# A change to a kernel

A Trainium2 kernel in raw Bass. Each change is traced through the code before it is run; then its result is given, and at the end why.

## The inputs

From the reference program:

~~~python
D_MODEL = 1024
BATCH = 1
SEQ = 512
DEPTH = 2
HEAD_DIM = 64
ROPE_THETA = 10000.0
Q_BLOCK = 128
A_HEADS = 8
A_KV_HEADS = 2
A_WINDOW = 128
B_HEADS = 4
IDX_HEADS = 4
IDX_DIM = 64
IDX_TOPK_MAX = 256
IDX_W_SCALE = (IDX_HEADS * IDX_DIM) ** -0.5
C_HEADS = 4
C_NOPE = 64
C_ROPE = 32
C_V = 64
C_Q_RANK = 256
C_KV_RANK = 128
A_Q = A_HEADS * HEAD_DIM
A_KV = A_KV_HEADS * HEAD_DIM
B_Q = B_HEADS * HEAD_DIM
B_KV = HEAD_DIM
IDX_Q = IDX_HEADS * IDX_DIM
IN_SPLITS = (A_Q, A_KV, A_KV, B_Q, B_KV, B_KV, IDX_Q, IDX_DIM, IDX_HEADS, C_Q_RANK, C_KV_RANK, C_ROPE)
IN_COLS = A_Q + 2 * A_KV + B_Q + 2 * B_KV + IDX_Q + IDX_DIM + IDX_HEADS + C_Q_RANK + C_KV_RANK + C_ROPE
MIX_WIDTH = A_HEADS * HEAD_DIM + B_HEADS * HEAD_DIM + C_HEADS * C_V
N_EXPERTS = 16
N_GROUPS = 4
EXPERTS_PER_GROUP = N_EXPERTS // N_GROUPS
TOP_K = 2
D_EXPERT = 256
DEEPNORM_ALPHA = (2 * DEPTH) ** 0.25
DEEPNORM_BETA = (8 * DEPTH) ** -0.25
LN_EPS = 1e-5
RMS_EPS = 1e-6
N_A_LAYERS = DEPTH // 2
def setup_inputs(seed=0):
    out = dict(first_inputs(seed))
    for name, value in second_inputs(seed + 1).items():
        if name != "x":
            out[name + "_2"] = value
    return out
def setup_inputs(seed=0):
    import zlib
    import numpy as np
    out = dict(_drawn_inputs(seed))
    spreads = {}
    factors = {'attn_sinks': 6.903, 'c_q_norm_g': 8.0, 'c_kv_norm_g': 8.0}
    for name, (base, spread) in spreads.items():
        noise = np.random.default_rng([zlib.crc32(name.encode()), seed]).standard_normal(out[name].shape)
        drawn = base * np.exp(spread * noise) if base else spread * noise
        out[name] = __import__('jax').numpy.asarray(drawn.astype(out[name].dtype))
    for name, factor in factors.items():
        out[name] = (out[name] * factor).astype(out[name].dtype)
    return out
~~~

## The kernel

This version passes the check below. Parts that the changes do not touch are left out, as marked.

~~~python
from contextlib import ExitStack
import numpy as np
import concourse.bass as bass
from concourse import mybir
F32, F32R, I32 = mybir.dt.float32, mybir.dt.float32r, mybir.dt.int32
ALU = mybir.AluOpType
ACT = mybir.ActivationFunctionType
AX = mybir.AxisListType
P, T, D, L = 128, 512, 1024, 2
KD = D // P
NT = T // P
HD = 64
ALPHA = float((2 * L) ** 0.25)
LN_EPS, RMS_EPS = 1e-5, 1e-6
TOPK = 128
# ... lines 16 to 19 left out
MASKED = -1.0e30
CAUSAL = -1.0e38
TAKEN = -3.0e38
J_ROPE, N_ROPE, J_UP, J_OUT, N_JOBS = 6, 11, 17, 18, 18 + 8
A_ROPE, A_UP, A_OUT, A_ROUTER, A_MOE, N_ACC = 6, 17, 25, 33, 34, 42
UNITS = 64
# ... lines 26 to 38 left out
BATCHES = 12
TWO_PI = (6.28125, 0.0019350051879882812, 3.019916050561733e-07)
PI_BELOW = 3.1415925
def build_program(nc, a, out):
    keys_dram = [nc.dram_tensor(f"keys_scratch_{n}", (P, KD * T), F32R, kind="Internal").ap() for n in ("hi", "lo")]
    with ExitStack() as ctx:
        cursor = [(nc.sbuf_base + 63) // 64 * 64]
        def sb(name, shape, dt=F32):
# ... lines 47 to 49 left out
            assert cursor[0] <= nc.sbuf_usable_end, name
# ... lines 51 to 59 left out
        xs_lo = sb("xs_lo", [P, KD, T], F32R)
# ... lines 61 to 74 left out
        ident, ones = sb("ident", [P, P]), sb("ones", [P, 1])
        pick = sb("pick", [P, 64])
        small = sb("small", [P, 64])
        ngain = sb("ngain", [P, 13, KD])
# ... lines 79 to 94 left out
        maskb = sb("mask_b", [P, NT, T])
        rl = sb("index_relu", [P, 2, T])
        prob, probt = sb("prob", [P, 4, T]), sb("prob_t", [P, 2, T])
# ... lines 98 to 100 left out
        rows_o = sb("rows_o", [P, 2, T])
# ... lines 102 to 169 left out
        ps = ctx.enter_context(nc.psum_tensor("ps", [P, 8, T], F32))
        STAT, RB, MB, CENTRE = 2, 3, 4, 0
        sem = lambda name: ctx.enter_context(nc.semaphore(name))
# ... lines 173 to 193 left out
        s_full, masked, p_exp, p_norm = sem("s_full"), sem("masked"), sem("p_exp"), sem("p_norm")
        pt_full, pt_copied = sem("pt_full"), sem("pt_copied")
        o_full, o_hi_done, o_split = sem("o_full"), sem("o_hi_done"), sem("o_split")
        sink_in, sink_done, rows_ready = sem("sink_in"), sem("sink_done"), sem("rows_ready")
        ot_full, ot_hi_done, ot_split = sem("o_turned_full"), sem("o_turned_hi_done"), sem("o_turned_split")
# ... lines 199 to 228 left out
        NORM = {n: 6 + i for i, n in enumerate(
            ["ffn0", "ffn0_out", "pool", "pool_out", "ffn1", "ffn1_out", "ffn2", "ffn2_out",
             "dilated", "dilated_out", "ffn3", "ffn3_out"])}
# ... lines 232 to 234 left out
        GAIN = {"ffn0": 0, "ffn0_out": 1, "pool": 2, "pool_out": 3, "ffn1": 4, "ffn1_out": 5, "ffn2": 6,
                "ffn2_out": 7, "dilated": 8, "dilated_out": 9, "ffn3": 10, "ffn3_out": 11, "keys": 12}
        COPIES = 12
        def batches():
            for qt in range(NT):
                k0 = max(qt - 1, 0)
                yield dict(sinks=True, tiles=slice(0, 4), at=qt * P, units=[
                    dict(q=heads[64 * h:64 * h + 64, t, qt * P:qt * P + P],
                         keys=[(heads[64 * h:64 * h + 64, 4, k0 * P:qt * P + P], 0)],
                         W=(qt - k0 + 1) * P, mask=mask_a[:, (0 if qt else P):2 * P], scale=0.125,
                         sink=4 * h + t, col=4 * h + t, o=P * t + 64 * h,
                         v=[va[:, b, 64 * h:64 * h + 64] for b in range(k0, qt + 1)]) for t in range(4) for h in range(2)])
            for qt in range(NT):
                yield dict(sinks=False, tiles=slice(6, 8), at=qt * P, units=[
                    dict(q=qc[0:96, h, qt * P:qt * P + P], keys=[(kc[0:96, h, 0:qt * P + P], 0)],
                         W=(qt + 1) * P, mask=mask_c[:, (3 - qt) * P:T], scale=96 ** -0.5, sink=None, col=h, o=64 * h,
                         v=[vc[:, b, 64 * h:64 * h + 64] for b in range(qt + 1)]) for h in range(4)])
            for qt in range(NT):
                yield dict(sinks=False, tiles=slice(4, 6), at=qt * P, units=[
                    dict(q=heads[64 * (h % 2):64 * (h % 2) + 64, 5 + h // 2, qt * P:qt * P + P],
                         keys=[(heads[64 * (h % 2):64 * (h % 2) + 64, 7, 0:qt * P + P], 0)],
                         W=(qt + 1) * P, mask=maskb[:, qt, 0:(qt + 1) * P], scale=0.125, sink=None, col=h, o=64 * h,
                         v=[vb[:, b, 0:64] for b in range(qt + 1)]) for h in range(4)])
        def units_d(e):
            for c in range(4):
                cols = slice(c * P, c * P + P)
                for h in range(2):
                    r = slice(64 * h, 64 * h + 64)
                    yield dict(q=[dq[r, g, cols] for g in range(3)],
                               keys=[(dq[r, 3, :], 0), (dq[r, 4, cols], T), (dq[r, 5, cols], T + P)],
                               W=T + 2 * P, mask=c, scale=0.125, sink=None,
                               v=[dv[:, b, 3 * P * e + g * P + 64 * h:3 * P * e + g * P + 64 * h + 64]
                                  for b, g in ((0, 0), (1, 0), (2, 0), (3, 0), (c, 1), (c, 2))],
                               row=64 * h, at=c * P)
        def by_class(t, ordered=False):
            return t.rearrange("p (c i) -> p c i", c=4) if ordered else t.rearrange("p (i c) -> p c i", c=4)
        def key_place(m):
            if m in KEY_TILES[0]:
                return tuple(t[:, :, :].rearrange("p a (k t) -> p (a k) t", t=T)[:, m, :] for t in (w2_hi, w2_lo))
            return hs_hi[:, GK - KD + m, :], hs_lo[:, GK - KD + m, :]
        def norm_tile(m):
            return (tmp, rot)[m // 2 % 2][:, m % 2, :]
        BA, UD = list(batches()), [list(units_d(e)) for e in range(2)]
# ... lines 278 to 284 stand in the diff
            return ps[:, b:b + 2, :].rearrange("p b t -> p (b t)")
        turned_bank = ps[:, D_T:D_T + 2, :].rearrange("p b t -> p (b t)")
        def wide_out(pair):
            return ps[:, D_O[pair % 2], 0:P]
        KEY_TILES = [(0, 1, 2), (3, 4, 5), (6, 7)]
        waited = sem("waited")
        def hold(eng, sem_, value):
            eng.wait_ge(sem_, value)
            eng.sem_inc(waited, 1)
        block = ctx.enter_context(nc.Block())
        @block.sync
        def _(sp):
            def load(jp, s, n, src):
                sp.wait_ge(w_split, 2 * jp + s + 1)
                sp.dma_start(stage[:, s, 0:n], src).then_inc(w_landed[s], 16)
            for s in range(2):
                half = slice(s * KD // 2, (s + 1) * KD // 2)
                sp.dma_start(x[:, half, :].rearrange("p k t -> p (k t)"),
                             a["xT"][:, half.start * T:half.stop * T]).then_inc(x_landed[s], 16)
                load(0, s, W_FULL, a["w_in"][4 + FIRST[s][1]])
            for dst, src in ((flat(tabs), a["tab"]), (tabc[:, :], a["tabc"]),
                             (mask_a[:, :], a["mask_a"]), (mask_c[:, :], a["mask_c"]), (tri[:, :], a["tri"]),
                             (ident[:, :], a["ident"]), (wr[:, :], a["w_router"]),
                             (rbias[:, :].rearrange("p (a n) -> p a n", a=1), a["rbias"].partition_broadcast(P)), (flat(ngain), a["ngain"])):
# ... lines 309 to 365 left out
            for name in SECOND:
# ... lines 367 to 377 left out
                elif name == "pool":
# ... lines 379 to 406 left out
        def _(pool):
# ... lines 408 to 451 left out
            for name in ("ffn0_out", "pool", "pool_out", "ffn1", "ffn1_out", "ffn2"):
# ... lines 453 to 460 left out
            add_up(SQ["ffn2_out"])
# ... lines 462 to 467 left out
            for name in ("dilated_out", "ffn3", "ffn3_out"):
                add_up(SQ[name])
        @block.tensor
        def _(pe):
# ... lines 472 to 478 left out
            def first_tile(fill, outs):
# ... lines 480 to 484 left out
                for o, hi, _ in outs:
                    pe.matmul(o, hi, xs_lo[:, 0, :], start=False, stop=False)
            def first_pair(jp, ap, fill, banks, meanwhile=None):
                for s in range(2):
                    begin(jp, s, ap, s)
                for k in range(KD):
# ... lines 491 to 496 left out
                    for s in range(2):
                        last = three(ps[:, banks[s], :], w_hi[:, s, k * P:k * P + P], w_lo[:, s, k * P:k * P + P],
                                     xs_hi[:, k, :], xs_lo[:, k, :], k == 0, k == KD - 1)
                        if k == KD - 1:
                            last.then_inc(acc_full, 1)
            def first_four(jp, ap, fill, M3=P, meanwhile=None):
# ... lines 503 to 505 left out
                for k in range(KD):
# ... lines 507 to 513 left out
                    for q, M in enumerate((P, P, P, M3)):
                        at = slice(k * M, k * M + M)
                        last = three(ps[0:M, FOUR_BANKS[q], :], FOUR_HI[q][:, at], FOUR_LO[q][:, at],
                                     xs_hi[:, k, :], xs_lo[:, k, :], k == 0, k == KD - 1)
# ... lines 518 to 530 left out
            def turn(n, b, N, bank):
                pe.wait_ge(v_evacuated, n + 1)
                for t in range(NT):
                    last = pe.transpose(ps[:, bank, t * N:t * N + N], rot[0:N, b, t * P:t * P + P], ident[0:N, 0:N])
# ... lines 535 to 561 left out
            def spread_mean(n, b):
                pe.wait_ge(mean_ready, n + 1)
                for q in range(NT):
                    last = pe.matmul(ps[:, b, q * P:q * P + P], small[:, 8 + q:9 + q].to_broadcast([P, P]), ident[:, :],
# ... lines 566 to 580 left out
            def keep_clock(n, b=7, w=NT):
                for _ in range(n):
                    pe.matmul(ps[:, b, 0:w * P], ident[:, :], ident[:, :].unsqueeze(1).to_broadcast([P, w, P]), start=True, stop=True)
# ... lines 584 to 590 left out
            def centred(m, b):
                pe.matmul(ps[:, b, :], ident[:, :], x[:, m, :], start=True, stop=False)
                for q in range(NT):
                    last = pe.matmul(ps[:, b, q * P:q * P + P], small[:, 8 + q:9 + q].to_broadcast([P, P]), ident[:, :],
                                     start=False, stop=q == NT - 1)
                last.then_inc(mean_out, 1)
            def spread(n, banks):
                pe.wait_ge(rstd_ready, n + 1)
                for i, b in enumerate(banks):
                    for q in range(NT):
                        last = pe.matmul(ps[:, b, q * P:q * P + P],
                                         small[:, 4 * i + q:4 * i + q + 1].to_broadcast([P, P]), ident[:, :],
                                         start=True, stop=True)
                last.then_inc(rb_full, 1)
            def scores(un, n, banks):
                b = banks[n % len(banks)]
                q = un["q"] if isinstance(un["q"], list) else [un["q"]]
                for i, (k, at) in enumerate(un["keys"]):
                    w = k.shape[-1]
                    last = pe.matmul(ps[:, b + at // T, at % T:at % T + w], q[i], k, start=True, stop=True)
                last.then_inc(s_full, 1)
            def transposes(un, n, probs, bank, ring):
                for i in range(un["W"] // P):
                    last = pe.transpose(ps[:, bank + i // 4, (i % 4) * P:(i % 4) * P + P], probs[:, n % ring, i * P:i * P + P],
                                        ident[:, :])
                last.then_inc(pt_full, 1)
            def attend(l):
                c0, N = l * UNITS, len(UN)
                def mix(n):
                    un = UN[n]
# ... lines 621 to 627 stand in the diff
                                         start=i == 0, stop=i == nb - 1)
                    last.then_inc(o_full, 1)
# ... lines 630 to 657 stand in the diff
                    both = [U[2 * p], U[2 * p + 1]]
                    for i in range(3):
                        for h in range(2):
                            k, at = both[h]["keys"][i]
                            o = wide_scores(h)[:, at:at + k.shape[-1]]
                            last = pe.matmul(o, both[h]["q"][i], k, start=True, stop=True)
                            if i == 2:
                                last.then_inc(s_full, 1)
                def turned(n):
                    pe.wait_ge(p_norm, d0 + n + 1)
                    if n >= 1:
                        pe.wait_ge(pt_copied, c0 + n)
                    for i in range(6):
                        last = pe.transpose(turned_bank[:, i * P:i * P + P], dprob[n % 4][:, i * P:i * P + P], ident[:, :])
                    last.then_inc(pt_full, 1)
                def pair_mix(p):
                    pe.wait_ge(pt_copied, c0 + 2 * p + 2)
# ... lines 675 to 683 left out
                for p in range(-1, N + 1):
                    if 0 <= p < N:
# ... lines 686 to 688 left out
                    if 0 <= p < N:
                        turned(2 * p + 1)
                    if p + 2 < N:
                        pe.wait_ge(masked, c0 + 2 * (p + 1) + 2)
                        pair_scores(p + 2)
            def moe(l, c):
# ... lines 695 to 705 left out
                for k in range(4, KD):
                    for t in range(NT):
                        last = pe.transpose(ps[:, 4 + t, (k % 4) * P:(k % 4) * P + P], x[:, k, t * P:t * P + P], ident[:, :])
# ... lines 709 to 733 left out
                for t in range(NT):
                    last = pe.matmul(ps[:, 3, t * P:t * P + P], rt[:, 7, 40 + t:41 + t].to_broadcast([P, P]), ident[:, :],
# ... lines 736 to 738 left out
                for i in range(NTILES):
                    last = pe.transpose(ps[:, 2, i * E:i * E + E], gt2[:, i * P:i * P + P], ident[0:E, 0:E])
# ... lines 741 to 749 left out
                def turn_h(st):
                    pe.wait_ge(h_done, st0 + st + 1)
                    for f in range(2):
                        last = pe.transpose(ps[:, 2 + st % 2, f * P:f * P + P], h_slot[:, st % 2, f * P:f * P + P], ident[:, :])
# ... lines 754 to 801 left out
            for l in range(L):
                j, c = l * JL, l * AL
                def index_scores(n):
                    qt, h = IX[n]
# ... lines 806 to 813 left out
                    pe.matmul(ps[:, 6 + n % 2, 0:(qt + 1) * P], heads[r, 8 + h // 2, qt * P:qt * P + P],
                              heads[r, 10, 0:(qt + 1) * P], start=True, stop=True).then_inc(ix_full, 1)
                if l == 0:
                    for s in range(2):
                        job(j, s, c, s, xs_hi, xs_lo, waits=(xs_ready, 0))
                else:
                    first_four(j, c, 2 * l, M3=68)
                for i in range(2 if l == 0 else 4, 17):
                    late = {2: 2, 3: 2}.get(i // 2, 0) if l > 0 else 0
                    job(j + i // 2, i % 2, c + i // 2 - late, i % 2, xs_hi, xs_lo, M={"kr": 64, "vb": 68}.get(FIRST[i][0], P),
# ... lines 824 to 865 left out
                def mixed(k):
                    if k == 0:
                        pe.wait_ge(ot_split, l * BATCHES + 8)
                    if k == 4:
                        hold(pe, ot_split, l * BATCHES + BATCHES)
                with_stats(l * 16, lambda m: job(j + 9 + m // 2, m % 2, c + 12 + (m + 1) // 2, 1 - m % 2, xs_hi, xs_lo,
# ... lines 872 to 880 left out
                def rows(k):
                    for t in range(NT):
                        last = pe.transpose(ps[:, 4 + t, (k % 4) * P:(k % 4) * P + P], x[:, k, t * P:t * P + P], ident[:, :])
# ... lines 884 to 886 left out
                for k in range(KD):
# ... lines 888 to 891 left out
                    last = three(ps[0:E, 1, :], wr_hi[:, k * E:k * E + E], wr_lo[:, k * E:k * E + E],
                                 xs_hi[:, k, :], xs_lo[:, k, :], k == 0, k == KD - 1)
# ... lines 894 to 903 left out
                for t in range(NT):
                    last = pe.transpose(ps[:, STAT, t * E:t * E + E], gates_t[:, t * P:t * P + P], ident[0:E, 0:E])
# ... lines 906 to 911 left out
            def first_jobs(name, j, c, hi=xs_hi, lo=xs_lo):
# ... lines 913 to 924 left out
            def dense(name):
                j, c, n = JS[name], AS[name], int(name[3])
                first_jobs(name, j, c)
                for g in range(2):
                    with pe.Fori(4 - 4 * g, GK) as i:
                        for s in range(2):
                            job(j + 15 * g + i, s, c + 15 * g + i, s, xs_hi, xs_lo)
# ... lines 932 to 944 left out
            def pooling():
                j, c = JS["pool"], AS["pool"]
                first_jobs("pool", j, c)
                with pe.Fori(2, 4) as i:
                    for s in range(2):
                        job(j + i, s, c + i, s, xs_hi, xs_lo)
# ... lines 951 to 954 left out
                with_stats(SQ["pool_out"], lambda m: job(j + 8 + m // 2, m % 2, c + 8 + m // 2, m % 2, xs_hi, xs_lo,
# ... lines 956 to 960 left out
            def dilated():
                j, c = JS["dilated"], AS["dilated"]
                def two_pairs(p2):
                    n_rope, n_unit, n_v = L * N_ROPE + p2 * 12, L * UNITS + p2 * 16, p2 * 6
                    for e in range(2):
# ... lines 966 to 968 left out
                        for i in range(6):
                            hi, lo = (xs_hi, xs_lo) if i < 3 else (ks_hi, ks_lo)
# ... lines 971 to 976 left out
                            elif p2 + e > 0 or i > 1:
# ... lines 978 to 1006 left out
        def _(act):
# ... lines 1008 to 1021 left out
            def take_x(name):
                for m in range(KD):
# ... lines 1024 to 1027 left out
                    nc.scalar.activation(hi, t, ACT.Identity, scale=ngain[:, GAIN[name], m:m + 1]).then_inc(xs_hi_done, 1)
# ... lines 1029 to 1031 left out
            def layer_norm(f, g):
                for m in range(KD):
                    act.wait_ge(tile_ready, 8 * f + m + 1)
                    for o in (x[:, m, :], xs_hi[:, m, :]):
                        last = nc.scalar.activation(o, norm_tile(m), ACT.Identity, bias=lng[:, g + 1, m:m + 1],
                                                    scale=lng[:, g, m:m + 1])
                    last.then_inc(xs_hi_done, 1)
            def last_layer_norm():
                f = 2 * L
                for m in range(KD):
                    act.wait_ge(tile_ready, 8 * f + m + 1)
                    nc.scalar.activation(x[:, m, :], norm_tile(m), ACT.Identity, bias=lng[:, 3, m:m + 1], scale=lng[:, 2, m:m + 1])
                    nc.scalar.activation(xs_hi[:, m, :], norm_tile(m), ACT.Identity, bias=lng_f[:, 1, m:m + 1],
                                         scale=lng_f[:, 0, m:m + 1]).then_inc(xs_hi_done, 1)
# ... lines 1046 to 1052 left out
            def attend(l):
                c0, N = l * UNITS, len(UN)
                def exps(n):
                    un = UN[n]
                    B, i, b = un["B"], un["col"], n % S_RING
                    act.wait_ge(masked, c0 + n + 1)
                    if n == 0 or UN[n - 1]["last"]:
                        if B >= 2:
                            act.wait_ge(rows_ready, l * BATCHES + B - 1)
                    nc.scalar.activation(prob[:, b, 0:un["W"]], prob[:, b, 0:un["W"]], ACT.Exp, bias=nmax[:, B % 2, i:i + 1],
                                         scale=-1.0, accum_out=sums_a[:, B % 2, i:i + 1]).then_inc(p_exp, 1)
                    if un["last"] and BA[B]["sinks"]:
                        act.wait_ge(sink_in, l * NT + B + 1)
                        nc.scalar.activation(sink_e[:, B % 2, :], sink_e[:, B % 2, :], ACT.Exp).then_inc(sink_done, 1)
                for n in range(2):
                    exps(n)
                for n in range(N + 6):
                    if n + 2 < N:
                        exps(n + 2)
                    if n < N:
                        W = UN[n]["W"]
                        act.wait_ge(pt_full, c0 + n + 1)
# ... lines 1075 to 1087 stand in the diff
                def exps(n):
                    b = n % 4
                    act.wait_ge(masked, c0 + n + 1)
                    nc.scalar.activation(dprob[b], dprob[b], ACT.Exp, bias=col[:, b, 0:1],
                                         scale=-1.0, accum_out=col[:, b, 1:2]).then_inc(p_exp, 1)
                def turned(n):
                    act.wait_ge(pt_full, c0 + n + 1)
                    if n >= 4:
                        act.wait_ge(o_full, o0 + n // 2 - 1)
                    copy(dprobt[n % 4], turned_bank[:, 0:768]).then_inc(pt_copied, 1)
                exps(0)
                exps(1)
                for p in range(N + 1):
                    if p < N:
                        turned(2 * p)
                    if p + 1 < N:
                        exps(2 * p + 2)
# ... lines 1105 to 1107 left out
                    if p < N:
                        turned(2 * p + 1)
                    if p + 1 < N:
# ... lines 1111 to 1119 left out
            def down_squares(n0, j1, c1, n_w, after, Y=y):
# ... lines 1121 to 1132 left out
                elif after in PAIRED:
# ... lines 1134 to 1137 left out
                elif after == "ffn3":
# ... lines 1139 to 1218 left out
            for l in range(L):
                j, c = l * JL, l * AL
                act.preload_act_table(ACT.Exp)
                def index_relu(n):
                    qt, h = IX[n]
# ... lines 1224 to 1226 left out
                    nc.scalar.activation(rl[:, n % 2, 0:(qt + 1) * P], ps[:, 6 + n % 2, 0:(qt + 1) * P], ACT.Relu,
                                         scale=1.0 / 16).then_inc(ix_relu, 1)
                for i in range(17):
# ... lines 1230 to 1236 left out
                    elif i + 2 < 18:
# ... lines 1238 to 1244 left out
                    elif kind == "c":
# ... lines 1246 to 1248 left out
                    elif kind in ("va", "vb"):
                        N = P if kind == "va" else 68
                        act.wait_ge(acc_full, 2 * c + i + 1)
                        copy(rot[0:N, i % 2, :], ps[0:N, bank, :]).then_inc(v_evacuated, 1)
                        act.drain().then_inc(acc_free[i % 2], 1)
                    for at, m, N, o, turned in ((4, 0, 68, vb, 6), (9, 1, P, va, 5)):
                        if i == at:
                            act.wait_ge(v_turned, 2 * l + m + 1)
                            copy(flat(o), ps[:, turned, 0:NT * N]).then_inc(act_copied, 1)
# ... lines 1258 to 1288 left out
                nc.scalar.activation(rt[:, 1, :], ps[:, STAT, 0:NT * E], ACT.Tanh, scale=0.5).then_inc(r_tanh, 1)
# ... lines 1290 to 1345 left out
            for m in range(8):
# ... lines 1347 to 1349 left out
                nc.scalar.activation(xs_hi[:, m, :], ps[:, m % 2, :], ACT.Identity, scale=pgain[:, m:m + 1]).then_inc(xs_hi_done, 1)
# ... lines 1351 to 1358 left out
            for p2 in range(2):
                for e in range(2):
# ... lines 1361 to 1378 left out
                    attend_wide(UD[e], L * UNITS + p2 * 16 + 8 * e,
                                lambda un: dm_hi[:, 2 * p2 + e, un["at"]:un["at"] + P])
# ... lines 1381 to 1383 left out
        def _(v):
            V = nc.vector
            tt, ts, stt = V.tensor_tensor, V.tensor_scalar, V.scalar_tensor_tensor
# ... lines 1387 to 1392 left out
            def norm_columns(n, kind, n0):
# ... lines 1394 to 1399 left out
                if kind == "ln":
                    ts(mean, ps[:, STAT, 4:8], -1.0 / D, None, ALU.mult)
# ... lines 1402 to 1406 left out
                    ts(var[:, 0:4], var[:, 0:4], LN_EPS, None, ALU.add)
                elif kind == "rms":
                    ts(var[:, 0:4], ps[:, STAT, 0:4], 1.0 / D, RMS_EPS, ALU.mult, ALU.add)
                else:
                    ts(var[:, 0:4], ps[:, STAT, 0:4], 1.0 / 256, RMS_EPS, ALU.mult, ALU.add)
                    ts(var[:, 4:8], ps[:, STAT, 4:8], 1.0 / 128, RMS_EPS, ALU.mult, ALU.add)
                v.drain()
                r, var, t = r[:, 0:w], var[:, 0:w], t[:, 0:w]
                ts(r.bitcast(I32), var.bitcast(I32), -0.5, float(0x5F3759DF), ALU.mult, ALU.add)
# ... lines 1416 to 1435 left out
            def low_part(name, m):
                v.wait_ge(xs_hi_done, 8 * FILL[name] + m + 1)
                t, hi, lo = x[:, m, :], xs_hi[:, m, :].bitcast(F32), xs_lo[:, m, :]
                if name == "dilated":
                    t, hi, lo = by_class(t), by_class(hi, True), by_class(lo, True)
                stt(lo, t, ngain[:, GAIN[name], m:m + 1], hi, ALU.mult, ALU.subtract).then_inc(xs_ready, 1)
            def attention_norm(n, f, n0):
# ... lines 1443 to 1449 left out
                V.tensor_copy(rstd[:, :], ps[:, RB, :])
                v.drain()
                for i in range(KD + 3):
                    if i in by_tensor:
                        v.wait_ge(mean_out, n // 3 * KD + by_tensor.index(i) + 2)
                        tt(norm_tile(i), ps[:, 4 + by_tensor.index(i) % 4, :], rstd[:, :], ALU.mult).then_inc(tile_ready, 1)
                    elif i < KD:
                        tt(norm_tile(i), x[:, i, :], rstd[:, :], ALU.mult).then_inc(tile_ready, 1)
                    if i >= 3:
                        v.wait_ge(xs_hi_done, 8 * f + i - 2)
                        tt(xs_lo[:, i - 3, :], x[:, i - 3, :], xs_hi[:, i - 3, :].bitcast(F32), ALU.subtract).then_inc(xs_ready, 1)
            def layer_norm(n, f, src, n0, last=False):
# ... lines 1462 to 1468 left out
                for i in range(KD + lag):
# ... lines 1470 to 1473 left out
                    if i >= lag:
                        m = i - lag
                        if last:
                            low_part("ffn0", m)
                        else:
                            v.wait_ge(xs_hi_done, 8 * f + m + 1)
                            tt(xs_lo[:, m, :], x[:, m, :], xs_hi[:, m, :].bitcast(F32), ALU.subtract).then_inc(xs_ready, 1)
                    v.drain()
            def rope(a2, r, b, dst, cos, sin, bank=None):
                bank = b if bank is None else bank
                v.wait_ge(acc_full, a2 + 1)
                v.wait_ge(rot_ready, r + 1)
                tt(dst, ps[:, bank:bank + 1, :], cos, ALU.mult)
                tt(tmp[:, b:b + 1, :], rot[:, b:b + 1, :], sin, ALU.mult).then_inc(acc_free[b], 1)
                v.drain()
                tt(dst, dst, tmp[:, b:b + 1, :], ALU.add).then_inc(heads_ready, 1)
            def top_round(work):
                v.drain()
                V.max(max8[:, :], work)
                v.drain()
# ... lines 1494 to 1500 stand in the diff
                    if n >= S_RING:
# ... lines 1502 to 1508 stand in the diff
                        v.drain()
                        tt(sink_e[:, s_, :], nmax[:, s_, :], nsink[:, :], ALU.subtract).then_inc(sink_in, 1)
                def normalise(B):
                    ba, s_ = BA[B], B % 2
                    nh = len(ba["units"])
                    v.wait_ge(p_exp, c0 + LAST[B] + 1)
                    total = sums_a[:, s_, 0:nh]
                    if ba["sinks"]:
                        v.wait_ge(sink_done, l * NT + B + 1)
                        tt(total, total, sink_e[:, s_, :], ALU.add)
                        v.drain()
                    V.reciprocal(rinv[:, s_, 0:nh], total)
                    v.drain()
                    v.wait_ge(o_full, c0 + LAST[B] + 1)
                    if B >= 2:
                        v.wait_ge(ot_full, l * BATCHES + B - 1)
                    r = rinv[:, s_, 0:nh]
                    if ba["sinks"]:
                        o, src = (ap.rearrange("p (t h d) -> p t h d", t=4, h=2) for ap in (rows_o[:, s_, :], ps[:, 6 + s_, :]))
                        r = r.rearrange("p (h t) -> p t h", h=2).unsqueeze(3).to_broadcast([P, 4, 2, 64])
                    else:
                        o, src = (ap[:, 0:256].rearrange("p (h d) -> p h d", h=4) for ap in (rows_o[:, s_, :], ps[:, 6 + s_, :]))
                        r = r.unsqueeze(2).to_broadcast([P, 4, 64])
                    tt(o, src, r, ALU.mult).then_inc(rows_ready, 1)
                def low(B):
                    ba = BA[B]
# ... lines 1535 to 1541 stand in the diff
                for n in range(N + 8):
                    if n + 2 < N:
                        mask_scores(n + 2)
                    if n - 3 in LAST:
# ... lines 1546 to 1559 stand in the diff
                    b = n % 4
                    if n >= 4:
                        v.wait_ge(pt_full, c0 + n - 3)
                    hold(v, s_full, c0 + n + 1)
                    V.tensor_tensor_reduce(dprob[b], wide_scores(n)[:, 0:768], mask_d[:, U[n]["mask"], :], -U[n]["scale"], 3.0e38, ALU.add, ALU.min,
                                           col[:, b, 0:1]).then_inc(masked, 1)
                def normalise(n):
                    b = n % 4
                    v.wait_ge(p_exp, c0 + n + 1)
                    V.reciprocal(col[:, b, 3:4], col[:, b, 1:2])
                    v.drain()
                    ts(dprob[b], dprob[b], col[:, b, 3:4], None, ALU.mult).then_inc(p_norm, 1)
                mask_scores(0)
                mask_scores(1)
                normalise(0)
                for p in range(N + 1):
                    if p + 1 < N:
                        mask_scores(2 * p + 2)
                    if p < N:
                        normalise(2 * p + 1)
                    if p + 1 < N:
                        mask_scores(2 * p + 3)
                        normalise(2 * p + 2)
                    if p >= 1:
                        un = U[2 * (p - 1)]
                        v.wait_ge(o_hi_done, d0 // 2 + p)
                        tt(lo_of(un), wide_out(p - 1), hi_of(un).bitcast(F32), ALU.subtract).then_inc(o_split, 1)
            def out_tile(ap, s, m, Y, add):
# ... lines 1588 to 1591 left out
                else:
                    ts(ym, ps[:, s:s + 1, :], 1.0, None, ALU.mult).then_inc(acc_free[s], 1)
            def out_tiles(j1, c1, n_w, after, Y, add, tile=None):
# ... lines 1595 to 1601 left out
                elif after == "same" or after in PAIRED:
# ... lines 1603 to 1607 left out
                elif after == "ffn3":
# ... lines 1609 to 1616 left out
            def router(l):
                v4 = lambda i: rt[:, i, :].rearrange("p (g e) -> p g e", e=TOKG)
                scores, biased, rank, chosen = rt[:, 2, :], rt[:, 3, :], rt[:, 4, :], rt[:, 5, :]
                gh = pairs[:, 0, 64:84]
                ts(scores, rt[:, 1, :], 0.5, 0.5, ALU.mult, ALU.add)
                v.drain()
                tt(biased.rearrange("p (t e) -> p t e", e=E), scores.rearrange("p (t e) -> p t e", e=E),
                   rbias[:, :].unsqueeze(1).to_broadcast([P, NT, E]), ALU.add)
                v.drain()
                def ranks(o, vals, g):
# ... lines 1627 to 1629 left out
                    tt(gt, other, own, ALU.is_gt)
# ... lines 1631 to 1636 left out
                    V.tensor_reduce(o, gt, AX.X, ALU.add)
                    v.drain()
                ranks(v4(4), v4(3), 16)
                ts(chosen, rank, 1.5, None, ALU.is_lt)
# ... lines 1641 to 1644 left out
                V.tensor_reduce(gsum, v4(6), AX.X, ALU.add)
                v.drain()
                ranks(grank.rearrange("p (t g) -> p t g", g=4), gsum.rearrange("p (t g) -> p t g", g=4), 4)
                V.memset(gh[:, 16:20], 0.0)
                ts(gh[:, 0:16], grank, 0.5, None, ALU.is_lt)
# ... lines 1650 to 1657 left out
                tt(rt[:, 6, :], scores, chosen, ALU.mult)
                v.drain()
                total, inv = rt[:, 7, 32:36], rt[:, 7, 36:40]
                V.tensor_reduce(total, rt[:, 6, :].rearrange("p (t e) -> p t e", e=E), AX.X, ALU.add)
                v.drain()
                V.reciprocal(inv, total)
# ... lines 1664 to 1670 left out
            def slots_of(l, gh):
# ... lines 1672 to 1679 left out
                ts(over_1, ranks_, P - 0.5, None, ALU.is_gt)
                m12 = more[:, 0:12].rearrange("p (g k) -> p g k", k=3)
                tt(m12, totals.unsqueeze(2).to_broadcast([P, 4, 3]), const(C_THR, 3).unsqueeze(1).to_broadcast([P, 4, 3]), ALU.is_gt)
                v.drain()
                V.tensor_reduce(n_over, m12, AX.X, ALU.add)
# ... lines 1685 to 1688 left out
                V.tensor_reduce(before, p16, AX.X, ALU.add)
# ... lines 1690 to 1698 left out
                V.tensor_reduce(tile_g, m12, AX.X, ALU.add)
                v.drain()
                tt(g4(pos), g4(pos), const(C_BASE, 4).unsqueeze(1).to_broadcast([P, NT, 4]), ALU.add)
                ts(gid[:, 0:3], tile_g, 3.0, None, ALU.min).then_inc(gid_ready, 1)
# ... lines 1703 to 1705 left out
                V.tensor_reduce(slot, g4(pos), AX.X, ALU.add)
                v.drain()
                for t in range(NT):
                    ts(sel[:, t, :], const(C_IOTA, SLOTS), slot[:, t:t + 1], None, ALU.is_equal).then_inc(sel_ready, 1)
            def experts(l):
# ... lines 1711 to 1728 left out
                for k in range(KD):
                    b, at = 4 * (k % 2), slice(k * P, k * P + P)
                    v.wait_ge(xg_full, 4 * (l * KD + k) + 2)
                    ts(xg_lo[:, 0:NT, at], by_tile(ps[:, b + 1, :]), 1.0, None, ALU.mult).then_inc(xg_by_dve, 1)
                    v.wait_ge(xg_full, 4 * (l * KD + k) + 3)
                    ts(xg_hi[:, NT:NTILES, at], by_tile(ps[:, b + 2, 0:SLOTS - T]), 1.0, None, ALU.mult).then_inc(xg_by_dve, 1)
                lo(0, 3)
                v.wait_ge(gs_full, l + 1)
                V.tensor_reduce(gate.rearrange("p (a j) -> p a j", j=4),
# ... lines 1738 to 1743 left out
                for st in range(STEPS):
# ... lines 1745 to 1756 left out
                    if 1 <= st <= NTILES:
                        if st == 1:
                            v.wait_ge(row_copied, l + 1)
                        ts(selt[:, st - 1, :], slot_row[:, :], dc[:, C_COL + st - 1:C_COL + st], None, ALU.is_equal).then_inc(selt_ready, 1)
# ... lines 1761 to 1768 left out
                tt(tmp[:, 0, :], ps[:, bank, :], rstd[:, :], ALU.mult).then_inc(acc_free[0], 1)
                v.drain().then_inc(gate_scaled, 1)
            def hidden(ap, n, k, bank=1):
                v.drain()
                v.wait_ge(acc_full, 2 * ap + 2)
                tt(hh[:, :], ps[:, bank, :], rstd[:, :], ALU.mult).then_inc(acc_free[1], 1)
                v.drain()
                v.wait_ge(sg_ready, n + 1)
                tt(hh[:, :], sg[:, :], hh[:, :], ALU.mult)
                v.drain()
                h3 = hh[:, :].rearrange("p (a t) -> p a t", a=1)
                ts(hs_hi[:, bass.ds(k, 1), :], h3, 1.0, None, ALU.mult)
                v.drain()
                tt(hs_lo[:, bass.ds(k, 1), :], h3, hs_hi[:, bass.ds(k, 1), :].bitcast(F32), ALU.subtract).then_inc(h_ready, 1)
            v.sem_inc(w_split, RING)
            for b in range(RING):
                v.sem_inc(acc_free[b], 1)
# ... lines 1786 to 1791 stand in the diff
                if m % 4 == 3:
                    split(0, m // 4, W_FULL)
# ... lines 1794 to 1801 stand in the diff
                ts(nsink[:, :], nsink[:, :], -1.0, None, ALU.mult)
                if l == L - 1:
                    for i in range(2):
                        tt(lng_f[:, i, :], lng[:, 2 + i, :], ngain[:, GAIN["ffn0"], :], ALU.mult)
                cos, sin = tabs[:, 0:1, :], tabs[:, 1:2, :]
                def index_sum(n):
                    qt, h = IX[n]
                    work, src, wcol = maskb[:, qt, 0:(qt + 1) * P], rl[:, n % 2, 0:(qt + 1) * P], vb[:, qt, 64 + h:65 + h]
                    if n == 0:
                        v.wait_ge(act_copied, l * COPIES + 1)
                        V.tensor_copy(maskb[:, 0, 0:P], mask_c[:, 3 * P:T])
                    v.drain()
                    v.wait_ge(ix_relu, l * len(IX) + n + 1)
                    if h == 0:
                        ts(work, src, wcol, None, ALU.mult).then_inc(ix_used, 1)
                    else:
                        stt(work, src, wcol, work, ALU.mult, ALU.add).then_inc(ix_used, 1)
                    if h == 3:
                        v.drain()
                        stt(work, mask_c[:, (3 - qt) * P:T], CAUSAL / MASKED, work, ALU.mult, ALU.add)
                rounds = [maskb[:, qt, 0:(qt + 1) * P] for qt in range(1, NT) for i in range(TOPK // 8)]
                early, n_rope = 0, 0
                for i in range(17):
# ... lines 1825 to 1834 left out
                    elif kind == "c":
# ... lines 1836 to 1842 left out
                    elif kind == "kr":
# ... lines 1844 to 1860 left out
                    for _ in range(ROUNDS_EARLY.get(i, 0)):
                        top_round(rounds[early])
# ... lines 1863 to 1872 left out
                attend(l, rounds[early:])
# ... lines 1874 to 1881 left out
                ts(dc[:, C_UPPER:C_UPPER + P], mask_a[:, 0:P], 0.0, None, ALU.is_equal)
# ... lines 1883 to 1892 left out
            def statistics(name):
# ... lines 1894 to 1897 left out
                V.tensor_copy(rstd[:, :], ps[:, RB, :])
                v.drain()
            def residual(name, t, after):
                norm(NORM[name], "rms", SQ[name], (lambda: rest_of_first(after)) if after else None)
                def scaled(m):
                    stt(tmp[:, m % 2, :], t[:, m, :], ngain[:, GAIN[name], m:m + 1], ps[:, RB, :], ALU.mult, ALU.mult)
# ... lines 1904 to 1930 left out
            def dense(name, after):
# ... lines 1932 to 1935 left out
                for g in range(2):
# ... lines 1937 to 1969 left out
                    if name == "ffn0" and g == 1:
                        v.wait_ge(tab_done, 2)
                        ts(dtab[:, 1, :], dtab[:, 1, :], dcol[:, 1:2], None, ALU.mult)
# ... lines 1973 to 1980 left out
            def angles():
                v.wait_ge(pos_landed, 32)
                ang, turns = sum2[:, :], sq[:, 0, :]
                V.tensor_copy(turns, sum1[:, :].bitcast(I32))
                v.drain()
                ts(ang, turns, dcol[:, 0:1], None, ALU.mult)
                v.drain()
            def reduce_angles(i):
                shift, ang, turns = (0.25, 0.0)[i], sum2[:, :], sq[:, 0, :]
                ts(turns, ang, 1.0 / (2 * np.pi), shift, ALU.mult, ALU.add)
                v.drain()
                ts(turns, turns, 12582912.0, None, ALU.add)
                v.drain()
                ts(turns, turns, 12582912.0, None, ALU.subtract)
# ... lines 1995 to 1999 left out
                if i == 0:
                    ts(o, o, float(np.pi / 2), None, ALU.add)
                    v.drain()
                ts(o, o, PI_BELOW, -PI_BELOW, ALU.min, ALU.max).then_inc(tab_in, 1)
                v.drain()
            def keys_input(ms):
                for m in ms:
                    stt(y[:, m, :], x[:, m, :], ngain[:, GAIN["keys"], m:m + 1], rstd[:, :], ALU.mult, ALU.mult).then_inc(hk_ready, 1)
# ... lines 2008 to 2014 left out
            V.memset(u0[:, 0:16], 0.0)
            V.memset(uw[:, 0, 0:16], 0.0)
            V.memset(uw[:, 1, 0:16], 0.0)
# ... lines 2018 to 2044 left out
            for m in range(KD):
                split(j + 5 + m // 2, m % 2, 2 * P if m < 6 else W_FULL)
                v.wait_ge(xs_hi_done, 8 * FILL["pool_out"] + m + 1)
                stt(xs_lo[:, m, :], ps[:, m % 2, :], pgain[:, m:m + 1], xs_hi[:, m, :].bitcast(F32), ALU.mult, ALU.subtract)\
# ... lines 2049 to 2061 left out
            for p2 in range(2):
                for e in range(2):
# ... lines 2064 to 2073 left out
                    attend_wide(UD[e], L * UNITS + p2 * 16 + 8 * e,
                                lambda un: dm_hi[:, 2 * p2 + e, un["at"]:un["at"] + P],
                                lambda un: dm_lo[:, 2 * p2 + e, un["at"]:un["at"] + P])
            def back_in_order(ap, s, m, Y, add):
                v.wait_ge(acc_full, 2 * ap + s + 1)
                ts(Y[:, bass.ds(m, 1), :].rearrange("p a (i c) -> p a c i", c=4),
# ... lines 2080 to 2091 left out
def first_constants():
# ... lines 2093 to 2102 left out
    mask_a = np.where((diff >= 0) & (diff < P), 0.0, MASKED)
    mask_c = np.zeros((P, T))
    mask_c[:, 3 * P:] = np.where(np.arange(P)[None, :] <= q, 0.0, MASKED)
# ... lines 2106 to 2108 left out
    mask_d = np.full((P, 4, T + 2 * P), MASKED)
    for c in range(4):
        d = (4 * np.arange(P) + c)[:, None] - t_all[None, :]
        mask_d[:, c, :T] = np.where((d >= 0) & (d <= P), 0.0, MASKED)
        d = np.arange(P)[:, None] - np.arange(P)[None, :]
        mask_d[:, c, T:T + P] = np.where(d >= 0, 0.0, MASKED)
        mask_d[:, c, T + P:] = np.where((d >= 0) & (d % 4 == 0), 0.0, MASKED)
# ... lines 2116 to 2120 left out
    return dict(tab=f(tab).reshape(P, -1), tabc=f(tabc), mask_a=f(mask_a), mask_c=f(mask_c), tri=f(tri),
                ident=np.eye(P, dtype=np.float32), mask_d=f(mask_d).reshape(P, -1), dcol=f(dcol), p_cnt=f(cnt))
def lay_out(i):
# ... lines 2124 to 2156 left out
    out["ngain"] = cat([cols(g) for g in i["norm_gain_2"].reshape(12, D)] + [cols(i["kv_norm_gain_2"])], axis=1)
# ... lines 2158 to 2185 left out
~~~

## The check

Each version is built for the chip and then run in the instruction-level simulator with its race detector on. The run must end, and the outputs must be finite and agree with the reference within bounds. A version can fail by a data race, a semaphore race, a deadlock, NaN or inf, wrong values, a read of memory that it has not written, or a refusal by the build. The simulator fills memory that was never written with NaN and refuses most reads of bytes that still belong to an earlier tile.

## Change 1, to the kernel above

~~~diff
--- before.py
+++ after.py
@@ -278,7 +278,7 @@
         UN = [dict(un, B=B, last=i == len(ba["units"]) - 1) for B, ba in enumerate(BA) for i, un in enumerate(ba["units"])]
         LAST = [n for n, un in enumerate(UN) if un["last"]]
         IX = [(qt, h) for qt in range(1, NT) for h in range(4)]
-        S_BANKS, S_RING = (2, 3, 1), 4
+        S_BANKS, S_RING = (0, 1, 2, 3), 4
         D_S, D_T, D_O = (2, 4), 6, (0, 1)
         def wide_scores(n):
             b = D_S[n % 2]
@@ -621,7 +621,7 @@
                     ba, nb = BA[un["B"]], un["W"] // P
                     if un is UN[0] or UN[n - 1]["last"]:
                         if un["B"] >= 2:
-                            pe.wait_ge(rows_ready, l * BATCHES + un["B"] - 1)
+                            pe.wait_ge(ot_split, l * BATCHES + un["B"] - 1)
                     pe.wait_ge(pt_copied, c0 + n + 1)
                     for i in range(nb):
                         last = pe.matmul(ps[:, 6 + un["B"] % 2, un["o"]:un["o"] + 64], probt[:, n % 2, i * P:i * P + P], un["v"][i],
@@ -630,28 +630,27 @@
                 def turn_rows(B):
                     nt = BA[B]["tiles"].stop - BA[B]["tiles"].start
                     pe.wait_ge(rows_ready, l * BATCHES + B + 1)
-                    if B > 0:
-                        pe.wait_ge(ot_split, l * BATCHES + B)
                     for i in range(nt):
-                        last = pe.transpose(ps[:, 0, i * P:i * P + P], rows_o[:, B % 2, i * P:i * P + P], ident[:, :])
+                        last = pe.transpose(ps[:, 6 + B % 2, i * P:i * P + P], rows_o[:, B % 2, i * P:i * P + P], ident[:, :])
                     last.then_inc(ot_full, 1)
                 keep_clock(2, 4)
-                for n in range(3):
+                for n in range(4):
                     scores(UN[n], n, S_BANKS)
                 keep_clock(4, 4)
                 for n in range(N + 5):
                     if n < N:
-                        if n > 0 and BA[UN[n]["B"]]["sinks"]:
+                        if 0 < n < 48:
                             keep_clock(1, 4 + n % 2, 1)
                         pe.wait_ge(p_exp, c0 + n + 1)
                         transposes(UN[n], n, prob, 4 + n % 2, S_RING)
-                    if n + 3 < N:
-                        pe.wait_ge(masked, c0 + n + 1)
-                        scores(UN[n + 3], n + 3, S_BANKS)
+                    if n % 2 == 0 and n + 4 < N:
+                        pe.wait_ge(masked, c0 + n + 2)
+                        for i in (n + 4, n + 5):
+                            scores(UN[i], i, S_BANKS)
                     if 0 <= n - 1 < N:
                         mix(n - 1)
-                    if n - 4 in LAST:
-                        turn_rows(LAST.index(n - 4))
+                    if n - 3 in LAST:
+                        turn_rows(LAST.index(n - 3))
             def attend_wide(U, c0):
                 N, d0 = len(U) // 2, c0 - L * UNITS
                 def pair_scores(p):
@@ -1075,13 +1074,13 @@
                         if n >= 2:
                             act.wait_ge(o_full, c0 + n - 1)
                         copy(probt[:, n % 2, 0:W], ps[:, 4 + n % 2, 0:W]).then_inc(pt_copied, 1)
-                    if n - 5 in LAST:
-                        B = LAST.index(n - 5)
+                    if n - 4 in LAST:
+                        B = LAST.index(n - 4)
                         ba = BA[B]
                         act.wait_ge(ot_full, l * BATCHES + B + 1)
                         nt = ba["tiles"].stop - ba["tiles"].start
                         copy(xs_hi[:, ba["tiles"], ba["at"]:ba["at"] + P],
-                             ps[:, 0, 0:nt * P].rearrange("p (a n) -> p a n", n=P)).then_inc(ot_hi_done, 1)
+                             ps[:, 6 + B % 2, 0:nt * P].rearrange("p (a n) -> p a n", n=P)).then_inc(ot_hi_done, 1)
             def attend_wide(U, c0, hi_of):
                 N, d0 = len(U) // 2, c0 - L * UNITS
                 o0 = L * UNITS + d0 // 2
@@ -1494,7 +1493,11 @@
                 V.match_replace(work, max8[:, :], work, TAKEN)
             def attend(l, rounds):
                 c0, N = l * UNITS, len(UN)
-                ROUND_UNITS = ([n for n in range(32) if n % 4 < 3] + list(range(32, 48, 2)))[:len(rounds)]
+                ROUND_UNITS = [n for n in range(32) if n % 16 in (0, 2, 4, 6, 8, 10, 12)] + list(range(32, 48, 2)) + [48, 50, 52, 53, 54, 56]
+                assert len(ROUND_UNITS) == len(rounds)
+                def causal_top(qt):
+                    work = maskb[:, qt, 0:(qt + 1) * P]
+                    ts(work, work, TAKEN * 0.99, MASKED, ALU.is_gt, ALU.mult)
                 def mask_scores(n):
                     un = UN[n]
                     b, W = n % S_RING, un["W"]
@@ -1502,7 +1505,7 @@
                         v.wait_ge(pt_full, c0 + n - S_RING + 1)
                     hold(v, s_full, c0 + n + 1)
                     init = 3.0e38 if un["sink"] is None else nsink[:, un["sink"]:un["sink"] + 1]
-                    V.tensor_tensor_reduce(prob[:, b, 0:W], ps[:, S_BANKS[n % 3], 0:W], un["mask"], -un["scale"], init, ALU.add, ALU.min,
+                    V.tensor_tensor_reduce(prob[:, b, 0:W], ps[:, S_BANKS[n % 4], 0:W], un["mask"], -un["scale"], init, ALU.add, ALU.min,
                                            nmax[:, un["B"] % 2, un["col"]:un["col"] + 1]).then_inc(masked, 1)
                     if un["last"] and BA[un["B"]]["sinks"]:
                         s_ = un["B"] % 2
@@ -1535,7 +1538,7 @@
                     nt = ba["tiles"].stop - ba["tiles"].start
                     at = (ba["tiles"], slice(ba["at"], ba["at"] + P))
                     v.wait_ge(ot_hi_done, l * BATCHES + B + 1)
-                    tt(xs_lo[:, at[0], at[1]], ps[:, 0, 0:nt * P].rearrange("p (a n) -> p a n", n=P),
+                    tt(xs_lo[:, at[0], at[1]], ps[:, 6 + B % 2, 0:nt * P].rearrange("p (a n) -> p a n", n=P),
                        xs_hi[:, at[0], at[1]].bitcast(F32), ALU.subtract).then_inc(ot_split, 1)
                 for n in range(2):
                     mask_scores(n)
@@ -1546,14 +1549,17 @@
                         normalise(LAST.index(n - 3))
                     if n in ROUND_UNITS:
                         top_round(rounds[ROUND_UNITS.index(n)])
-                    elif n == ROUND_UNITS[-1] + 1:
+                    elif n == 47:
                         v.drain()
-                        for qt in range(1, NT):
-                            work = maskb[:, qt, 0:(qt + 1) * P]
-                            ts(work, work, TAKEN * 0.99, MASKED, ALU.is_gt, ALU.mult)
+                        causal_top(1)
+                        causal_top(2)
                         v.drain()
-                    if n - 7 in LAST:
-                        low(LAST.index(n - 7))
+                    elif n == 57:
+                        v.drain()
+                        causal_top(3)
+                        v.drain()
+                    if n - 6 in LAST:
+                        low(LAST.index(n - 6))
             def attend_wide(U, c0, hi_of, lo_of):
                 N, d0 = len(U) // 2, c0 - L * UNITS
                 def mask_scores(n):
@@ -1786,6 +1792,8 @@
             v.sem_inc(place_free, 1)
             v.sem_inc(sq_used, 2)
             v.sem_inc(tile_ready, KD)
+            for name in ("ffn0_out", "ffn1_out", "ffn2_out", "ffn3_out"):
+                ts(ngain[:, GAIN[name], :], ngain[:, GAIN[name], :], 0.5, None, ALU.mult)
             for m in range(KD):
                 v.wait_ge(xs_hi_done, m + 1)
                 tt(xs_lo[:, m, :], x[:, m, :], xs_hi[:, m, :].bitcast(F32), ALU.subtract).then_inc(xs_ready, 1)
@@ -1794,8 +1802,6 @@
             v.wait_ge(const_landed, 144)
             v.wait_ge(wr_hi_done, 1)
             tt(wr_lo[:, :], wr[:, :], wr_hi[:, :].bitcast(F32), ALU.subtract).then_inc(wr_ready, 1)
-            for name in ("ffn0_out", "ffn1_out", "ffn2_out", "ffn3_out"):
-                ts(ngain[:, GAIN[name], :], ngain[:, GAIN[name], :], 0.5, None, ALU.mult)
             for l in range(L):
                 j, c = l * JL, l * AL
                 v.wait_ge(layer_landed, l * 48 + 48)
~~~

### Trace

1. Hunks in order.
- Constants: `S_BANKS` becomes (0,1,2,3); `S_RING` stays 4.
- PE `mix`: the wait moves from `rows_ready` to `ot_split`, same value; output is in bank 6+B%2.
- PE `turn_rows`: bank 0 becomes 6+B%2, the `ot_split` wait goes. Four scores are primed, then pairs are issued on even n; the turn moves from n-4 to n-3.
- ACT: the copy of the turned rows reads bank 6+B%2 at n-4.
- DVE: new `ROUND_UNITS` and an assert, `causal_top`, modulus 4, `low` on bank 6+B%2 at n-6, threshold steps at 47 and 57.
- DVE start: the halving of `ngain` moves ahead of the `xs_hi_done` loop and of `v.wait_ge(const_landed, 144)`.

2. Score banks. N = 32+16+16 = 64 units. PE primes units 0..3 in banks 0..3. At n=0 it waits `masked >= c0+2`, then writes units 4 and 5 into banks 0 and 1, whose readers were masks 0 and 1. At n=30 the wait is c0+32 and units 34, 35 take banks 2, 3, last read by masks 30 and 31. At n=58 the wait is c0+60, for units 62, 63; n=60 issues nothing. Each bank is released before its rewrite.

3. Could the pairing starve DVE? DVE at trip n runs `mask_scores(n+2)`, which needs `s_full` c0+n+3. For n=2 unit 4 is needed; PE issues it at n=0 after masks 0 and 1, which DVE does ahead of its loop, and after `p_exp` c0+1. ACT runs exps(0) and exps(1) ahead of its loop. The `prob` ring wait at unit 4 is `pt_full` c0+1, also given at PE trip 0. In the middle, unit 34 at DVE trip 32 needs PE trip 30, and that needs mask 31 from DVE trip 29. No loop appears.

4. Banks 6 and 7. Let a batch B end at unit L. PE finishes mix(L) at trip L+1, DVE normalises at L+3 (`o_full`, then `rows_ready`), and PE transposes at L+3 after `rows_ready >= B+1`. The transpose therefore overwrites bank 6+B%2 only after the DVE read. ACT copies at L+4 after `ot_full`; DVE `low` reads at L+6 after `ot_hi_done`, so the two readers are in turn. The next writer is batch B+2, whose mix waits `ot_split >= B+1`, exactly the increment of low(B). The lost wait in `turn_rows` guarded the single shared bank 0; with two banks the mix wait orders the same bank. Batch B+1 works in the other bank.

5. Deadlock from that later wait? With four-unit batches the first mix of B+2 is unit L+5, PE trip L+6. `low(B)` in DVE trip L+6 comes after `mask_scores(L+8)`. L is odd, so unit L+8 was issued as the second of the pair at PE trip L+3. That same DVE trip's ring wait is `pt_full` of unit L+4, given at PE trip L+4. ACT at L+4 needs `masked` for unit L+6 (DVE trip L+4) and `rows_ready` B+1 (DVE trip L+3). All precede PE trip L+6. For the final batch L=63: turn at PE 66 (range to 68), copy at ACT 67 (range to 69), low at DVE 69 (range to 71). In range.

6. Rounds. 14 units below 32, 8 from 32 to 46, and 6 more make 28, so the assert requires 20 early rounds of the 48. `ROUNDS_EARLY` is left out. With 20 early, 42 rounds are finished by unit 46, covering qt=1 and qt=2 (32). `causal_top(1)` and `(2)` at 47 precede mask use for unit 52 at DVE trip 50. The last qt=3 round is at 56, its threshold at 57, and unit 60 is masked at trip 58. Unit 48 uses qt=0, which has no rounds.

7. Is bank 0 free when `scores(UN[0])` starts? Previously bank 0 was first used by a later transpose. The waits between the jobs and attend are left out, so this stays open and carries no verdict. After the attention, bank 0's last reader is mask 60, ahead of later `p_exp` waits on PE.

8. The moved `ngain` lines. Who writes `ngain`? SP: the constants loop sends `(flat(ngain), a["ngain"])` as the ninth item, and nine DMAs of 16 give the 144 in `v.wait_ge(const_landed, 144)`. In the earlier version the halving stood after that wait. Now the DVE body is: `v.sem_inc(w_split, RING)`, the `acc_free` increments, `place_free`, `sq_used`, `tile_ready`, then at once `ts(ngain[:, GAIN[name], :], ngain[:, GAIN[name], :], 0.5, None, ALU.mult)` four times, for gain rows 1, 5, 7 and 11. Nothing in this printed run waits.

9. Could some earlier wait cover it? The next wait is `xs_hi_done >= m+1`, which comes after the halving and speaks of x. SP's own order offers nothing: it first sends x halves and the weight loads, whose `w_split` wait is met by DVE's first increment, and then issues the constants. That increment precedes the `ts`, so it does not order the `ts` before the DMA either. The Trainium skill's DMA page says only the full completion count on the semaphore shows that data has landed, and gives a fixed cost near 2 µs. DVE's first `ts` needs no data movement first.

10. Consequence. The DVE read and write of four `ngain` rows and the DMA write of the same bytes are unordered in both directions. Typically the `ts` reads the unwritten NaN fill, and the DMA later overwrites the result, losing the 0.5 factor and making four residual branches twice too large. The conflicting accesses exist on every schedule, and `const_landed` is waited on only afterwards.

11. Weighing: the attention rearrangement closes on `masked`, `rows_ready`, `ot_hi_done` and `ot_split`. The `ngain` conflict is certain. It would be expected to surface as an unordered DVE/DMA pair under the race detector; the unwritten read at the `ts` is the close second, and the missing halving would show only later. The forecast is a data race on `ngain`.

Verdict before the run: it fails with a data race (chance of passing: 4 in 100).

### Result

The version read memory that it had not written, or went out of bounds.

~~~text
RuntimeError: Attempt to read data for sbuf tensor ngain_65 (id: 22) accessed memory that's uninitialized
~~~

## Trying a fix

Steps 8 to 10 found it: the uninitialized bytes of `ngain_65` (id: 22) are those the moved halving `ts` reads before `v.wait_ge(const_landed, 144)`. The repair must put the halving behind that wait; directly behind it keeps it ahead of `wr_hi_done`.

~~~diff
--- before.py
+++ after.py
@@ -1793,6 +1793,4 @@
             v.sem_inc(sq_used, 2)
             v.sem_inc(tile_ready, KD)
-            for name in ("ffn0_out", "ffn1_out", "ffn2_out", "ffn3_out"):
-                ts(ngain[:, GAIN[name], :], ngain[:, GAIN[name], :], 0.5, None, ALU.mult)
             for m in range(KD):
                 v.wait_ge(xs_hi_done, m + 1)
@@ -1801,4 +1799,6 @@
                     split(0, m // 4, W_FULL)
             v.wait_ge(const_landed, 144)
+            for name in ("ffn0_out", "ffn1_out", "ffn2_out", "ffn3_out"):
+                ts(ngain[:, GAIN[name], :], ngain[:, GAIN[name], :], 0.5, None, ALU.mult)
             v.wait_ge(wr_hi_done, 1)
             tt(wr_lo[:, :], wr[:, :], wr_hi[:, :].bitcast(F32), ALU.subtract).then_inc(wr_ready, 1)
~~~

Nine constant DMAs of 16 make 144, so the halving now reads landed gains and nothing overwrites it afterwards. No count or space changes. The risk is a fault this one hid, since the run stopped before the attention: bank 0 at the first `scores`, which step 7 leaves open, or the new round and bank order. The printed waits of that part close, so a pass is more likely than not. Chance of passing: 81 in 100.

The patched version passed the check.

The pass confirms that the halving belongs behind the full `const_landed` count, and no second fault showed. The line that counts each constant load on `const_landed` is among those left out; nine loads of 16 fit the printed 144, and the run bears that out. The patch cures the fault and gives up the hoist ahead of the `xs_hi_done` loop; only the place before `wr_hi_done` remains of it. The attention hunks, with bank 0 of step 7, passed together, but none was tested alone, and the patched version was not run on a chip. No other place to mend shows.

## Why change 1 failed

The rule that decides is the check's own: a version can fail by a read of memory that it has not written, and the `ts` on `ngain` is such a read. The Trainium skill's DMA page adds that only the full completion count shows that data has landed. Before the change `v.wait_ge(const_landed, 144)` stood ahead of the halving and covered it.

A chip could be harmed too (not run): nothing in the printed lines orders the load and the `ts`. If the load lands later, it overwrites the result and the 0.5 is lost.

The trace in hindsight. Steps 8 and 9 found the right lines, and step 10 saw both the read of the fill and the later overwrite. Step 11 went wrong: "surface as an unordered DVE/DMA pair under the race detector; the unwritten read at the `ts` is the close second". It put the race report first.

The printed code pointed the other way. The `ts` has only `v.sem_inc` lines before it, while the load of `ngain` is last among the constants, so the read is likely to execute before the write. Step 10 also spoke of the NaN fill being read and the run going on to a lost factor, where the simulator refused the read.

A smaller slip is in step 5, which ties the `rows_ready` wait of B+1 to ACT trip L+4. With four-unit batches `exps` meets it at the first unit of batch B+2, unit L+5, in ACT trip L+3. DVE gives it in trip L+3, so that suspicion still closes. Step 7 left bank 0 open; the patched version passed with that hunk in place.

To carry over. When an instruction on constants is hoisted, check that it still stands behind the wait for the full count of the load that fills them. If it now runs at the engine's start while that load is issued late, expect this simulator to report the unwritten read, not a race.
